# A change to a kernel

A Trainium2 kernel in Tile for eight cores. Each change is traced through the code before it is run; then its result is given, and at the end why.

## The inputs

From the reference program:

~~~python
D_MODEL = 1024
BATCH = 1
SEQ = 512
DEPTH = 1
GRID_W = 64
CTX_LEN = 256
RET_W = D_MODEL // 2
RET_HEADS = 4
RET_HEAD_DIM = RET_W // RET_HEADS
RET_CHUNK = 128
ROPE_BASE = 10000.0
ROPE_FREQS = RET_HEAD_DIM // 4
FNET_W = D_MODEL // 4
FNET_GROUPS = 4
FNET_GROUP_DIM = FNET_W // FNET_GROUPS
GMLP_W = D_MODEL // 4
GMLP_GROUPS = 4
GMLP_GROUP_DIM = GMLP_W // GMLP_GROUPS
GMLP_CHUNK = 128
N_BRANCH = 3
D_FF = 4 * D_MODEL
EPS = 1e-6
IN_W = 4 * RET_W + FNET_W + 2 * GMLP_W + N_BRANCH * D_MODEL
IN_SPLITS = (RET_W, 2 * RET_W, 3 * RET_W, 4 * RET_W, 4 * RET_W + FNET_W,
             4 * RET_W + FNET_W + GMLP_W, 4 * RET_W + FNET_W + 2 * GMLP_W)
kernel_name = "hybrid_retention_fourier_sgu_prefix_dit"
_first_inputs = setup_float32
_narrow_inputs = setup_float32
~~~

The reference program's inputs, by name, type and shape, before any split over the cores:

~~~text
x: bfloat16 [1, 512, 1024]
c: bfloat16 [1, 1024]
ctx: bfloat16 [1, 256, 1024]
c_ctx: bfloat16 [1024]
w_mod: bfloat16 [1, 1024, 6144]
b_mod: bfloat16 [1, 6144]
g_pre_mix: bfloat16 [1, 1024]
g_post_mix: bfloat16 [1, 1024]
g_pre_mlp: bfloat16 [1, 1024]
g_post_mlp: bfloat16 [1, 1024]
w_in: bfloat16 [1, 1024, 5888]
ret_decay_logit: bfloat16 [1, 2, 4]
sgu_w_s: bfloat16 [1, 4, 128, 128]
sgu_b_s: bfloat16 [1, 4, 128]
sgu_norm: bfloat16 [1, 256]
w_branch_a: bfloat16 [1, 512, 1024]
w_branch_b: bfloat16 [1, 256, 1024]
w_branch_c: bfloat16 [1, 256, 1024]
w_out: bfloat16 [1, 1024, 1024]
w_up: bfloat16 [1, 1024, 4096]
w_down: bfloat16 [1, 4096, 1024]
~~~

## The kernel

This version passes the check below.

~~~python
import numpy as np
import ml_dtypes
from concourse import mybir
import concourse.bass as bass
from concourse.masks import make_identity
BF = mybir.dt.bfloat16
F32 = mybir.dt.float32
ACT = mybir.ActivationFunctionType
ALU = mybir.AluOpType
AX = mybir.AxisListType
C8 = ("core_a", "core_b", "hbm")
GROUPS = [list(range(8))]
EPS = 1e-6
def input_shard_spec():
    ab = ("core_a", "core_b")
    return {
        "c": (None, C8),
        "c_ctx": (C8,),
        "w_mod": (None, C8, None),
        "ret_decay_logit": (None, None, ab),
        "sgu_w_s": (None, ab, None, None),
        "sgu_b_s": (None, ab, None),
        "sgu_norm": (None, ab),
        "w_branch_a": (None, None, C8),
        "w_branch_b": (None, None, C8),
        "w_branch_c": (None, None, C8),
        "w_out": (None, C8, None),
        "w_up": (None, None, C8),
        "w_down": (None, C8, None),
    }
def _tables():
    freqs = 10000.0 ** (-np.arange(32) / 32.0)
    shared = np.zeros((128, 400))
    fa = np.outer(freqs, np.arange(8))
    fb = np.outer(freqs, np.arange(64))
    for q in range(2):
        shared[64 * q:64 * q + 32, 0:8] = np.cos(fa)
        shared[64 * q:64 * q + 32, 8:16] = np.sin(fa)
        shared[64 * q + 32:64 * q + 64, 16:80] = np.cos(fb)
        shared[64 * q + 32:64 * q + 64, 80:144] = np.sin(fb)
    i = np.arange(64)
    shared[i + 64, 144 + i] = -1.0
    shared[i, 144 + i + 64] = 1.0
    jk = np.outer(i, i) * (2 * np.pi / 64)
    shared[0:64, 272:336] = np.cos(jk) / 8.0
    shared[0:64, 336:400] = -np.sin(jk) / 8.0
    per = np.zeros((2, 128, 778))
    p = np.arange(128)
    for half in range(2):
        for res in range(4):
            k = half * 256 + 4 * np.arange(64) + res
            th = (np.outer(p, k) % 512) * (2 * np.pi / 512)
            c, sn = np.cos(th) / np.sqrt(512.0), np.sin(th) / np.sqrt(512.0)
            per[half, :, res * 128:res * 128 + 128] = np.concatenate([c, sn], axis=1)
            if res == 1:
                per[half, :, 512:640] = np.concatenate([-sn, c], axis=1)
            if res == 3:
                per[half, :, 640:768] = np.concatenate([sn, -c], axis=1)
        per[half, :, 768:772] = shared[:, 4 * half:4 * half + 4]
        per[half, :, 772:776] = shared[:, 8 + 4 * half:12 + 4 * half]
        per[half, :, 776] = half * 256
    sel = np.zeros((8, 2, 128))
    for pp in range(2):
        for m in range(128):
            sel[2 * (m // 32) + pp, pp, m] = 1.0
    t = np.arange(512)
    ang = np.concatenate([np.outer(freqs, t // 64), np.outer(freqs, t % 64)], axis=0)
    ang = np.concatenate([ang, ang], axis=0)
    rope = np.concatenate([np.cos(ang), np.sin(ang)], axis=1).astype(ml_dtypes.bfloat16)
    return rope, shared[:, 144:400].astype(ml_dtypes.bfloat16), per.astype(ml_dtypes.bfloat16), sel.astype(ml_dtypes.bfloat16)
def kernel(tc, ins, outs):
    nc = tc.nc
    V, S, P, T, Y = nc.vector, nc.scalar, nc.gpsimd, nc.tensor, nc.sync
    rope_np, shared_np, per_np, sel_np = _tables()
    rope_d = nc.inline_tensor(rope_np, name="rope_tab")
    shared_d = nc.inline_tensor(shared_np, name="shared_tab")
    per_d = nc.inline_tensor(per_np, name="percore_tab")
    sel_d = nc.inline_tensor(sel_np, name="sel_tab")
    from contextlib import ExitStack
    with ExitStack() as es:
        pool = es.enter_context(tc.sbuf_pool(name="sb", bufs=1))
        psp = es.enter_context(tc.psum_pool(name="ps", bufs=8))
        es.enter_context(tc.manual_schedule())
        def sb(shape, dt, name, tag=None):
            return pool.tile(shape, dt, name=name, tag=tag or name)
        cnt = [0]
        def bank(shape=(128, 512), dt=F32):
            cnt[0] += 1
            return psp.tile(list(shape), dt, name=f"bk{cnt[0]}", tag="bk")
        def after(later, earlier, reason="pace"):
            tc.add_manual_dep(later.ins, earlier.ins.name,
                              mybir.DependencyInfo(mybir.DependencyClass.Sync, mybir.DependencyReason.DATA), reason=reason)
        R1 = sb([128, 8, 32], F32, "R1")
        R2 = sb([128, 8, 32], F32, "R2")
        G = sb([128, 8, 512], BF, "G")
        RY = [[sb([128, 8, 128], BF, f"RY{a}{i}") for i in range(2)] for a in range(2)]
        H = [[sb([128, 8, 128], BF, f"H{a}{i}") for i in range(2)] for a in range(2)]
        RV = [[sb([128, 8, 128], BF, f"RV{a}{i}") for i in range(2)] for a in range(2)]
        OG = [sb([128, 8, 256], BF, f"OG{i}") for i in range(2)]
        cc = es.enter_context(tc.collective(
            replica_groups=GROUPS, sems=17,
            shared_outs=[R1[:], R2[:], G[:]] + [t[:] for z in (RY, H, RV) for w in z for t in w] + [o[:] for o in OG]))
        sems = list(cc.sems)
        def gather(dst, src):
            s = sems.pop(0)
            inc = cc.remote_dma_broadcast_einops(dst, src, remote_sem=s, repeat="R p f -> S p R f")
            cc.wait_inc(s, inc, acquire=[dst])
        def a2a(dst, src):
            s = sems.pop(0)
            inc = cc.remote_dma_broadcast_einops(dst, src, remote_sem=s, rearrange="R p S f -> S p R f")
            cc.wait_inc(s, inc, acquire=[dst])
        cT = sb([128, 2], BF, "cT")
        xs = sb([128, 4, 1024], BF, "xs", "xs_h")
        cs = sb([128, 2, 1024], BF, "cs", "cs_h")
        wm = sb([128, 6144], BF, "wm", "wm_dd")
        wk = sb([128, 8, 128], BF, "wk")
        wv = sb([128, 8, 128], BF, "wv")
        wq = sb([128, 8, 128], BF, "wq")
        wg = sb([128, 8, 128], BF, "wg")
        wfuv = sb([128, 8, 3, 64], BF, "wfuv")
        wgt = [sb([128, 8, 128], BF, f"wgt{i}") for i in range(3)]
        per = sb([128, 778], BF, "per")
        sh = sb([128, 256], BF, "sh")
        rope = sb([128, 1024], BF, "rope")
        xo = sb([64, 1024], BF, "xo")
        wa = sb([128, 4, 128], BF, "wa")
        wbc = sb([128, 4, 128], BF, "wbc")
        wo = sb([128, 1024], BF, "wo")
        wup = sb([128, 8, 512], BF, "wup")
        wdn = sb([128, 4, 1024], BF, "wdn")
        xv = ins["x"][0].rearrange("(t p) d -> p t d", p=128)
        wupv = ins["w_up"][0].rearrange("(k p) n -> p k n", p=128)
        win = ins["w_in"][0].rearrange("(k p) n -> p k n", p=128)
        Y.dma_start(out=cT[:, 0:1], in_=ins["c"][0, :].rearrange("(p o) -> p o", o=1))
        S.dma_start(out=cT[:, 1:2], in_=ins["c_ctx"][:].rearrange("(p o) -> p o", o=1))
        wmd = S.dma_start(out=wm[:, 0:2048], in_=ins["w_mod"][0, :, 0:2048])
        S.preload_act_table_set("natural_log_exp_and_others")
        Y.dma_start(out=xs[:, 0, :], in_=xv[:, 0, :])
        for t in range(1, 4):
            Y.dma_start(out=xs[:, t, :], in_=xv[:, t, :])
        pid = Y.partition_id()
        hh = pid // 2
        half_ = pid % 2
        q_ = []
        def load(out, in_, win_=6, dep=None):
            d = Y.dma_start(out=out, in_=in_)
            if dep is not None:
                after(d, dep)
            elif len(q_) >= win_:
                after(d, q_[-win_])
            q_.append(d)
            return d
        base_b = sb([128, 1], BF, "base_b")
        Y.dma_start(out=base_b[:], in_=per_d[bass.ds(half_, 1), :, 776:777].rearrange("o p f -> p (o f)"))
        ident = sb([128, 128], BF, "ident")
        make_identity(nc, ident[:])
        vrow1 = sb([24, 128], BF, "vrow1")
        vrow2 = sb([56, 128], BF, "vrow2")
        bm = ins["b_mod"][0].rearrange("(j p) -> j p", p=128)
        P.dma_start(out=vrow1[0:16, :], in_=bm[0:16, :])
        P.dma_start(out=vrow1[16:24, :], in_=ins["g_pre_mix"][0].rearrange("(j p) -> j p", p=128))
        lgt = sb([128, 2], BF, "lgt")
        ws = sb([128, 128], BF, "ws")
        gnr = sb([128, 64], BF, "gnr")
        bsc = sb([128, 1], BF, "bsc")
        selt = sb([8, 2, 128], BF, "selt")
        def loads(first):
            load(wk[:], win[:, :, bass.ds(hh * 128 + 512, 128)], dep=first)
            load(wv[:], win[:, :, bass.ds(hh * 128 + 1024, 128)])
            load(cs[:], ins["ctx"][0].rearrange("(t p) d -> p t d", p=128))
            load(rope[:], rope_d[:])
            load(sh[:], shared_d[:])
            load(wq[:], win[:, :, bass.ds(hh * 128, 128)])
            for b_ in range(1, 4):
                load(wfuv[:, :, b_ % 3, :], win[:, :, bass.ds(hh * 64 + 2048 + 256 * (b_ % 3), 64)])
            load(wg[:], win[:, :, bass.ds(hh * 128 + 1536, 128)])
            load(ws[:], ins["sgu_w_s"][0, 0])
            load(gnr[:], ins["sgu_norm"][:].broadcast_to([128, 64]))
            load(bsc[:], ins["sgu_b_s"][0, 0].rearrange("(p o) -> p o", o=1))
            load(wgt[0][:], win[:, :, bass.ds(pid * 128 + 2816, 128)])
            for a in range(2):
                load(xo[32 * a:32 * a + 32], ins["x"][0, bass.ds(pid * 32 + 256 * a, 32), :])
            load(per[:], per_d[bass.ds(half_, 1)].rearrange("o p f -> p (o f)"))
            for i in range(1, 3):
                load(wgt[i][:], win[:, :, bass.ds(pid * 128 + 2816 + 1024 * i, 128)])
            load(wa[:], ins["w_branch_a"][0].rearrange("(k p) n -> p k n", p=128))
            load(wbc[0:64], ins["w_branch_b"][0].rearrange("(k p) n -> p k n", p=64))
            load(wbc[64:128], ins["w_branch_c"][0].rearrange("(k p) n -> p k n", p=64))
            load(selt[:], sel_d[:])
            load(vrow2[0:32, :], bm[16:48, :])
            for j, nm in enumerate(["g_post_mix", "g_pre_mlp", "g_post_mlp"]):
                load(vrow2[32 + 8 * j:40 + 8 * j, :], ins[nm][0].rearrange("(j p) -> j p", p=128))
            load(wo[:], ins["w_out"][0])
            load(wup[:, 0:4], wupv[:, 0:4])
        P.dma_start(out=lgt[:], in_=ins["ret_decay_logit"][0].rearrange("a b -> b a").broadcast_to([128, 2]))
        iot = sb([128, 640], F32, "iot", "iot_a")
        P.iota(iot[:], pattern=[[1, 640]], base=-384, channel_multiplier=-1, allow_small_or_imprecise_dtypes=True)
        wu = sb([128, 512], BF, "wu")
        V.memset(wu[:], 0.0)
        epst = sb([128, 1], F32, "epst")
        V.memset(epst[:], EPS)
        one_d = sb([128, 128], BF, "one_d")
        V.memset(one_d[:], 1.0 / 1024.0)
        one_h = sb([128, 128], BF, "one_h")
        V.memset(one_h[:], 1.0 / 128.0)
        ones = sb([128, 64], BF, "ones")
        V.memset(ones[:], 1.0)
        def rsq(out, in_, bias=None):
            if bias is None:
                S.activation(out=out, in_=in_, func=ACT.Ln)
            else:
                S.activation(out=out, in_=in_, func=ACT.Ln, bias=bias)
            S.activation(out=out, in_=out, func=ACT.Exp, scale=-0.5)
        WB = [bank()]
        def warm(n, w=512):
            for _ in range(n):
                T.matmul(WB[0][:, 0:w], lhsT=wu[:, 0:128], rhs=wu[:, 0:w], start=True, stop=True)
        vpid = V.partition_id()
        vhalf = vpid % 2
        ce = sb([128, 2], F32, "ce")
        cb = sb([128, 2], BF, "cb")
        s1 = sb([128, 32], F32, "s1")
        sA = sb([128, 6], F32, "sA")
        sB = sb([128, 6], F32, "sB")
        rr = sb([128, 6], F32, "rr")
        junk = sb([128, 512], BF, "junk")
        junk2 = sb([128, 512], BF, "junk2")
        xb = [None] * 4
        def src(t):
            return xs[:, t, :] if t < 4 else cs[:, t - 4, :]
        def squares(t):
            S.activation(out=junk[:], in_=src(t)[:, 0:512], func=ACT.Square, scale=1.0 / 32.0, accum_out=sA[:, t:t + 1])
            V.scalar_tensor_tensor(out=junk2[:], in0=src(t)[:, 512:1024], scalar=1.0 / 1024.0, in1=src(t)[:, 512:1024],
                                   op0=ALU.mult, op1=ALU.mult, accum_out=sB[:, t:t + 1])
        def rnorm(t):
            c = slice(t, t + 1)
            V.scalar_tensor_tensor(out=sA[:, c], in0=sA[:, c], scalar=EPS, in1=sB[:, c], op0=ALU.add, op1=ALU.add)
            S.activation(out=rr[:, c], in_=sA[:, c], func=ACT.Ln)
            S.activation(out=rr[:, c], in_=rr[:, c], func=ACT.Exp, scale=-0.5)
        dgr = sb([128, 2, 128], BF, "dgr")
        def dscale(t):
            V.tensor_scalar(out=dgr[:, t - 4, :], in0=ident[:], scalar1=rr[:, t:t + 1], scalar2=None, op0=ALU.mult)
        def scale_t(t, a, eng=1):
            d = src(t)[:, a * 512:a * 512 + 512]
            if eng:
                return V.tensor_scalar(out=d, in0=d, scalar1=rr[:, t:t + 1], scalar2=None, op0=ALU.mult)
            return S.activation(out=d, in_=d, func=ACT.Copy, scale=rr[:, t:t + 1])
        def trans(t):
            for k in range(8):
                T.transpose(xb[k // 2][:, k % 2, t * 128:t * 128 + 128], src(t)[:, k * 128:k * 128 + 128], ident[:])
        def stat(t0, t1):
            V.scalar_tensor_tensor(out=sA[:, t0:t1], in0=sA[:, t0:t1], scalar=EPS, in1=sB[:, t0:t1], op0=ALU.add, op1=ALU.add)
        warm(11)
        S.activation(out=ce[:], in_=cT[:], func=ACT.Exp, scale=-1.0)
        V.tensor_scalar(out=ce[:], in0=ce[:], scalar1=1.0, scalar2=None, op0=ALU.add)
        V.reciprocal(out=ce[:], in_=ce[:])
        V.tensor_tensor(out=cb[:], in0=cT[:], in1=ce[:], op=ALU.mult)
        squares(0)
        pv = bank([128, 64])
        pm = pv[:, 0:32].rearrange("p (a b) -> p a b", b=2)
        for j in range(16):
            T.matmul(pm[:, j, :], lhsT=wm[:, j * 128:j * 128 + 128], rhs=cb[:], start=True, stop=True)
        stat(0, 1)
        rsq(rr[:, 0:1], sA[:, 0:1])
        scale_t(0, 0)
        loads(scale_t(0, 1))
        S.copy(out=s1[:], in_=pv[:, 0:32])
        gather(R1[:], s1[:])
        for i in range(4):
            xb[i] = bank([128, 2, 512], BF)
        trans(0)
        squares(1)
        squares(2)
        stat(1, 3)
        rsq(rr[:, 1:3], sA[:, 1:3])
        squares(3)
        warm(7)
        T.matmul(pv[:, 32:56], lhsT=vrow1[:], rhs=ident[0:24, 0:24], start=True, stop=True)
        vT = sb([128, 80], F32, "vT")
        S.copy(out=vT[:, 0:24], in_=pv[:, 32:56])
        scale_t(1, 0)
        scale_t(1, 1)
        warm(2)
        trans(1)
        stat(3, 4)
        rsq(rr[:, 3:4], sA[:, 3:4])
        scale_t(2, 0)
        scale_t(2, 1)
        trans(2)
        scale_t(3, 0)
        scale_t(3, 1, 0)
        warm(1)
        trans(3)
        lx = sb([128, 2], F32, "lx")
        la = sb([128, 2], F32, "la")
        lg = sb([128, 2], F32, "lg")
        basef = sb([128, 1], F32, "basef")
        P.tensor_copy(out=basef[:], in_=base_b[:])
        P.tensor_scalar(out=lg[:], in0=lgt[:], scalar1=0.0, scalar2=None, op0=ALU.min)
        P.tensor_scalar(out=lx[:], in0=lg[:], scalar1=2.0, scalar2=None, op0=ALU.mult)
        P.tensor_tensor(out=lx[:], in0=lx[:], in1=lgt[:], op=ALU.subtract)
        m4 = sb([128, 4, 32], F32, "m4")
        m1 = sb([128, 32], F32, "m1")
        P.tensor_tensor(out=m4[:], in0=R1[:, 0:4, :], in1=R1[:, 4:8, :], op=ALU.add)
        P.tensor_tensor(out=m4[:, 0:2], in0=m4[:, 0:2], in1=m4[:, 2:4], op=ALU.add)
        P.tensor_tensor(out=m1[:], in0=m4[:, 0], in1=m4[:, 1], op=ALU.add)
        m1v = m1[:].rearrange("p (a b) -> p a b", b=2)
        P.tensor_tensor(out=m1v, in0=m1v, in1=vT[:, 0:16].unsqueeze(2).broadcast_to([128, 16, 2]), op=ALU.add)
        P.tensor_scalar(out=m1v[:, 8:16, :], in0=m1v[:, 8:16, :], scalar1=1.0, scalar2=None, op0=ALU.add)
        P.tensor_tensor(out=m1v[:, 8:16, :], in0=m1v[:, 8:16, :], in1=vT[:, 16:24].unsqueeze(2).broadcast_to([128, 8, 2]), op=ALU.mult)
        hT = sb([128, 8, 512], BF, "hT")
        hcT = sb([128, 8, 256], BF, "hcT")
        hq = sb([128, 8, 256], BF, "hq")
        nlg = sb([128, 1], F32, "nlg")
        bf_ = sb([128, 1], F32, "bf_")
        bb_ = sb([128, 1], F32, "bb_")
        c2 = sb([128, 1], F32, "c2")
        c3 = sb([128, 1], F32, "c3")
        S.activation(out=la[:], in_=lx[:], func=ACT.Exp)
        S.activation(out=la[:], in_=la[:], func=ACT.Ln, bias=1.0)
        P.tensor_tensor(out=lg[:], in0=lg[:], in1=la[:], op=ALU.subtract)
        P.tensor_scalar(out=nlg[:], in0=lg[:, 1:2], scalar1=-1.0, scalar2=None, op0=ALU.mult)
        P.tensor_scalar(out=bf_[:], in0=basef[:], scalar1=256.0, scalar2=lg[:, 0:1], op0=ALU.add, op1=ALU.mult)
        P.tensor_scalar(out=bb_[:], in0=basef[:], scalar1=-512.0, scalar2=nlg[:], op0=ALU.add, op1=ALU.mult)
        P.tensor_tensor(out=c2[:], in0=basef[:], in1=nlg[:], op=ALU.mult)
        P.tensor_scalar(out=c3[:], in0=basef[:], scalar1=lg[:, 0:1], scalar2=c2[:], op0=ALU.mult, op1=ALU.subtract)
        ms1 = sb([128, 640], F32, "ms1", "z0")
        P.tensor_scalar(out=ms1[:], in0=iot[:], scalar1=lg[:, 0:1], scalar2=c3[:], op0=ALU.mult, op1=ALU.add)
        def modul(dst, srcp, k, b, eng):
            if eng:
                V.tensor_scalar(out=dst, in0=srcp, scalar1=m1v[:, 8 + k, b:b + 1], scalar2=m1v[:, k, b:b + 1], op0=ALU.mult, op1=ALU.add)
            else:
                S.activation(out=dst, in_=srcp, func=ACT.Identity, scale=m1v[:, 8 + k, b:b + 1], bias=m1v[:, k, b:b + 1])
        KO = (0, 2, 1, 3, 6, 7, 4, 5)
        KC = (0, 4, 1, 5, 2, 6, 3, 7)
        for k, e in ((2, 1), (0, 0), (3, 1), (1, 0), (6, 1), (4, 0), (7, 1), (5, 1)):
            modul(hT[:, k, :], xb[k // 2][:, k % 2, :], k, 0, e)
        KT = bank()
        VB = bank([128, 4, 128])
        for k in KO:
            T.matmul(KT[:], lhsT=wk[:, k, :], rhs=hT[:, k, :], start=(k == 0), stop=(k == 5))
        for k in range(8):
            for t in range(4):
                T.matmul(VB[:, t, :], lhsT=hT[:, k, t * 128:t * 128 + 128], rhs=wv[:, k, :],
                         start=(k == 0 and t == 0), stop=(k == 7), skip_group_check=True)
        M = sb([128, 640], BF, "M")
        MC = sb([128, 384], BF, "MC")
        E1 = sb([128, 384], BF, "E1")
        E2 = sb([128, 384], BF, "E2")
        DK = 128.0 ** -0.5
        V.tensor_copy(out=hq[:], in_=hT[:, :, bass.ds(vhalf * 256, 256)])
        S.activation(out=E1[:], in_=iot[:, 256:640], func=ACT.Exp, scale=lg[:, 0:1], bias=bf_[:])
        squares(4)
        ks = sb([128, 512], BF, "ks")
        S.activation(out=ks[:], in_=KT[:], func=ACT.Copy, scale=DK)
        squares(5)
        kr = sb([128, 512], BF, "kr")
        kt = sb([128, 512], BF, "kt")
        cosf = rope[:, 0:512]
        sinf = rope[:, 512:1024]
        P.tensor_tensor(out=kr[:], in0=ks[:], in1=cosf, op=ALU.mult)
        rot = sh[:, 0:128]
        RK = bank()
        T.matmul(RK[:], lhsT=rot, rhs=ks[:], start=True, stop=True)
        ms2 = sb([128, 640], F32, "ms2", "z1")
        V.scalar_tensor_tensor(out=ms2[:], in0=iot[:], scalar=nlg[:], in1=ms1[:], op0=ALU.mult, op1=ALU.min)
        V.scalar_tensor_tensor(out=sA[:, 4:6], in0=sA[:, 4:6], scalar=EPS, in1=sB[:, 4:6], op0=ALU.add, op1=ALU.add)
        rsq(rr[:, 4:6], sA[:, 4:6])
        S.activation(out=M[:], in_=ms2[:], func=ACT.Exp, bias=c2[:])
        S.activation(out=E2[:], in_=iot[:, 256:640], func=ACT.Exp, scale=nlg[:], bias=bb_[:])
        dscale(4)
        dscale(5)
        V.tensor_tensor(out=kt[:], in0=RK[:], in1=sinf, op=ALU.mult)
        P.tensor_tensor(out=MC[:], in0=E1[:], in1=E2[:], op=ALU.add)
        P.tensor_tensor(out=kr[:], in0=kr[:], in1=kt[:], op=ALU.add)
        QB = bank([128, 256])
        for k in range(8):
            T.matmul(QB[:], lhsT=wq[:, k, :], rhs=hq[:, k, :], start=(k == 0), stop=(k == 7))
        cbk = [bank([128, 2, 256]) for _ in range(4)]
        for t in range(2):
            for k in KC:
                T.matmul(cbk[k // 2][:, k % 2, t * 128:t * 128 + 128], lhsT=src(4 + t)[:, k * 128:k * 128 + 128],
                         rhs=dgr[:, t, :], start=True, stop=True)
        qs = sb([128, 256], BF, "qs")
        S.copy(out=qs[:], in_=QB[:])
        vv = sb([128, 6, 128], BF, "vv")
        S.copy(out=vv[:, 0:4, :], in_=VB[:])
        for k in range(4):
            modul(hcT[:, k, :], cbk[k // 2][:, k % 2, :], k, 1, 0)
            modul(hcT[:, 4 + k, :], cbk[2 + k // 2][:, k % 2, :], 4 + k, 1, 1)
        RQ = bank([128, 256])
        T.matmul(RQ[:], lhsT=rot, rhs=qs[:], start=True, stop=True)
        UB = bank([128, 256])
        for c in range(2):
            for k in range(8):
                T.matmul(UB[:, 128 * c:128 + 128 * c], lhsT=hq[:, k, c * 128:c * 128 + 128],
                         rhs=wfuv[:, k, 1:3, :].rearrange("p b n -> p (b n)"), start=(k == 0), stop=(k == 7))
        qr = sb([128, 256], BF, "qr")
        qt = sb([128, 256], BF, "qt")
        uvg = sb([128, 256], F32, "uvg")
        ux = sb([128, 256], F32, "ux")
        GC = 2.0 * 0.7978845608028654
        V.tensor_tensor(out=qr[:], in0=qs[:], in1=cosf[:, bass.ds(vhalf * 256, 256)], op=ALU.mult)
        V.tensor_tensor(out=qt[:], in0=RQ[:], in1=sinf[:, bass.ds(vhalf * 256, 256)], op=ALU.mult)
        V.tensor_tensor(out=qr[:], in0=qr[:], in1=qt[:], op=ALU.add)
        V.tensor_scalar(out=ux[:], in0=UB[:], scalar1=-8.0, scalar2=None, op0=ALU.max)
        V.scalar_tensor_tensor(out=uvg[:], in0=ux[:], scalar=GC * 0.044715, in1=ux[:], op0=ALU.mult, op1=ALU.mult)
        V.scalar_tensor_tensor(out=uvg[:], in0=uvg[:], scalar=GC, in1=ux[:], op0=ALU.add, op1=ALU.mult)
        CB = bank([128, 4, 128])
        for k in KC:
            T.matmul(CB[:, 0:2, :].rearrange("p a b -> p (a b)"), lhsT=wk[:, k, :], rhs=hcT[:, k, :], start=(k == 0), stop=(k == 7),
                     skip_group_check=True)
            for t in range(2):
                T.matmul(CB[:, 2 + t, :], lhsT=hcT[:, k, t * 128:t * 128 + 128], rhs=wv[:, k, :],
                         start=False, stop=(k == 7), skip_group_check=True)
        kc = sb([128, 256], BF, "kc")
        S.activation(out=kc[:], in_=CB[:, 0:2, :].rearrange("p a b -> p (a b)"), func=ACT.Copy, scale=DK)
        S.copy(out=vv[:, 4:6, :], in_=CB[:, 2:4, :])
        pr = sb([128, 6, 256], BF, "pr")
        def scores(j2):
            b = bank([128, 2, 256])
            for jj in range(2):
                j = 2 * j2 + jj
                lhs = kr[:, j * 128:j * 128 + 128] if j < 4 else kc[:, (j - 4) * 128:(j - 4) * 128 + 128]
                T.matmul(b[:, jj, :], lhsT=lhs, rhs=qr[:], start=True, stop=True)
            return b
        def masked(j2, b):
            for jj in range(2):
                j = 2 * j2 + jj
                mk = M[:, 384 - 128 * j:640 - 128 * j] if j < 4 else MC[:, 128 - 128 * (j - 4):384 - 128 * (j - 4)]
                V.tensor_tensor(out=pr[:, j, :], in0=b[:, jj, :], in1=mk, op=ALU.mult)
        b0 = scores(0)
        b1 = scores(1)
        b2 = scores(2)
        FB = bank([128, 4, 64])
        for t in range(4):
            for k in range(8):
                T.matmul(FB[:, t, :], lhsT=hT[:, k, t * 128:t * 128 + 128], rhs=wfuv[:, k, 0, :], start=(k == 0), stop=(k == 7))
        b0s = sb([128, 2, 256], BF, "b0s")
        S.copy(out=b0s[:], in_=b0[:])
        for jj in range(2):
            P.tensor_tensor(out=pr[:, jj, :], in0=b0s[:, jj, :], in1=M[:, 384 - 128 * jj:640 - 128 * jj], op=ALU.mult)
        S.activation(out=uvg[:], in_=uvg[:], func=ACT.Exp, scale=-1.0)
        S.activation(out=uvg[:], in_=uvg[:], func=ACT.Ln, bias=1.0)
        S.activation(out=uvg[:], in_=uvg[:], func=ACT.Exp, scale=-1.0)
        masked(1, b1)
        masked(2, b2)
        fs = sb([128, 4, 64], F32, "fs")
        S.copy(out=fs[:], in_=FB[:])
        V.tensor_tensor(out=uvg[:], in0=uvg[:], in1=ux[:], op=ALU.mult)
        uv = uvg[:].rearrange("p (c x n) -> p c x n", c=2, x=2)
        sv = sb([128, 2], F32, "sv")
        for c in range(2):
            V.scalar_tensor_tensor(out=junk2[:, 0:64], in0=uv[:, c, 1, :], scalar=1.0 / 64.0, in1=uv[:, c, 1, :],
                                   op0=ALU.mult, op1=ALU.mult, accum_out=sv[:, c:c + 1])
        rsq(sv[:], sv[:], epst[:])
        fe = sb([128, 2, 64], F32, "fe")
        fd = sb([128, 2, 64], BF, "fd")
        f02 = sb([128, 2, 64], BF, "f02")
        vn = sb([128, 2, 64], BF, "vn")
        su = sb([128, 2, 64], BF, "su")
        for c in range(2):
            V.scalar_tensor_tensor(out=vn[:, c, :], in0=uv[:, c, 1, :], scalar=sv[:, c:c + 1], in1=gnr[:], op0=ALU.mult, op1=ALU.mult)
        P.tensor_tensor(out=fe[:], in0=fs[:, 0:2, :], in1=fs[:, 2:4, :], op=ALU.add)
        P.tensor_tensor(out=fd[:], in0=fs[:, 0:2, :], in1=fs[:, 2:4, :], op=ALU.subtract)
        P.tensor_tensor(out=f02[:, 0, :], in0=fe[:, 0, :], in1=fe[:, 1, :], op=ALU.add)
        P.tensor_tensor(out=f02[:, 1, :], in0=fe[:, 0, :], in1=fe[:, 1, :], op=ALU.subtract)
        wst = sb([128, 128], BF, "wst")
        bw = bank([128, 128], BF)
        T.transpose(bw[:], ws[:], ident[:])
        S.copy(out=wst[:], in_=bw[:])
        bscf = sb([128, 1], F32, "bscf")
        P.tensor_copy(out=bscf[:], in_=bsc[:])
        UG = bank([128, 256])
        for k in range(8):
            T.matmul(UG[:], lhsT=wg[:, k, :], rhs=hq[:, k, :], start=(k == 0), stop=(k == 7))
        th = sb([128, 256], F32, "th")
        gx = sb([128, 256], F32, "gx")
        V.tensor_scalar(out=gx[:], in0=UG[:], scalar1=-40.0, scalar2=None, op0=ALU.max)
        def gate_mm(b, i, k0, k1):
            for k in range(k0, k1):
                T.matmul(b[:], lhsT=wgt[i][:, k, :], rhs=hT[:, k, :], start=(k == 0), stop=(k == 7))
        OT = bank([128, 256])
        for j in range(6):
            T.matmul(OT[:], lhsT=vv[:, j, :], rhs=pr[:, j, :], start=(j == 0), stop=(j == 5))
        pk = sb([128, 512], BF, "pk")
        gate0 = bank()
        gate_mm(gate0, 0, 0, 2)
        SG = bank([128, 2, 64])
        for c in range(2):
            T.matmul(SG[:, c, :], lhsT=wst[:], rhs=vn[:, c, :], start=True, stop=True)
        osq = sb([128, 256], BF, "osq")
        S.activation(out=th[:], in_=gx[:], func=ACT.Exp, scale=-1.0)
        S.activation(out=th[:], in_=th[:], func=ACT.Ln, bias=1.0)
        S.activation(out=osq[:], in_=OT[:], func=ACT.Square)
        S.activation(out=th[:], in_=th[:], func=ACT.Exp, scale=-1.0)
        MS = bank([128, 256])
        T.matmul(MS[:], lhsT=one_h[:], rhs=osq[:], start=True, stop=True)
        FP = bank([64, 4, 128])
        T.matmul(FP[:, 1, :], lhsT=fd[:, 0, :], rhs=per[:, 128:256], start=True, stop=False)
        T.matmul(FP[:, 1, :], lhsT=fd[:, 1, :], rhs=per[:, 512:640], start=False, stop=True)
        T.matmul(FP[:, 3, :], lhsT=fd[:, 0, :], rhs=per[:, 384:512], start=True, stop=False)
        T.matmul(FP[:, 3, :], lhsT=fd[:, 1, :], rhs=per[:, 640:768], start=False, stop=True)
        T.matmul(FP[:, 0, :], lhsT=f02[:, 0, :], rhs=per[:, 0:128], start=True, stop=True)
        T.matmul(FP[:, 2, :], lhsT=f02[:, 1, :], rhs=per[:, 256:384], start=True, stop=True)
        V.tensor_tensor(out=gx[:], in0=gx[:], in1=th[:], op=ALU.mult)
        fp = sb([64, 4, 128], BF, "fp")
        S.copy(out=fp[:], in_=FP[:])
        bxo = bank([128, 8, 64], BF)
        for k in range(8):
            T.transpose(bxo[:, k, :], xo[:, k * 128:k * 128 + 128], ident[0:64, 0:64])
        xoT = sb([128, 8, 64], F32, "xoT")
        ST = bank([128, 256], BF)
        for c in range(2):
            V.scalar_tensor_tensor(out=su[:, c, :], in0=SG[:, c, :], scalar=bscf[:], in1=uv[:, c, 0, :], op0=ALU.add, op1=ALU.mult)
            T.transpose(ST[64:128, c * 128:c * 128 + 128], su[:, c, :], ident[:])
        FO = bank([64, 4, 64])
        T.matmul(FO[:], lhsT=sh[0:64, 128:192], rhs=fp[:, :, 0:64], start=True, stop=False)
        T.matmul(FO[:], lhsT=sh[0:64, 192:256], rhs=fp[:, :, 64:128], start=False, stop=True)
        gate_mm(gate0, 0, 2, 8)
        V.tensor_tensor(out=gx[:], in0=OT[:], in1=gx[:], op=ALU.mult)
        ro = sb([128, 256], F32, "ro")
        S.activation(out=ro[:], in_=MS[:], func=ACT.Ln, bias=epst[:])
        V.tensor_copy(out=pk[64:128, 256:512], in_=ST[64:128, :])
        S.activation(out=ro[:], in_=ro[:], func=ACT.Exp, scale=-0.5)
        S.copy(out=pk[0:64, 256:512].rearrange("p (j r) -> p r j", r=4), in_=FO[:])
        pkw = V.tensor_tensor(out=pk[:, 0:256], in0=gx[:], in1=ro[:], op=ALU.mult)
        S.copy(out=xoT[:], in_=bxo[:])
        gather(G[:], pk[:])
        load(wm[:, 2048:6144], ins["w_mod"][0, :, 2048:6144], dep=pkw)
        load(wup[:, 4:8], wupv[:, 4:8], dep=pkw)
        J = sb([128, 4, 32], F32, "J")
        for g in range(2):
            P.tensor_tensor(out=J[:, g, :], in0=ident[:, 64 * g:64 * g + 32], in1=ident[:, 64 * g + 32:64 * g + 64], op=ALU.add)
        P.tensor_tensor(out=J[:, 0, :], in0=J[:, 0, :], in1=J[:, 1, :], op=ALU.add)
        for g in range(1, 4):
            P.tensor_copy(out=J[:, g, :], in_=J[:, 0, :])
        gs = []
        for i in range(3):
            b = gate0 if i == 0 else bank()
            if i:
                gate_mm(b, i, 0, 8)
            g_ = sb([128, 512], BF, f"gs{i}")
            gz = sb([128, 640], F32, f"gzz{i}", ("z0", "z1", "iot_a")[i])
            for cs_ in ((slice(0, 512),) if i < 2 else (slice(0, 256), slice(256, 512))):
                V.tensor_scalar(out=gz[:, cs_], in0=b[:, cs_], scalar1=-40.0, scalar2=None, op0=ALU.max)
                S.activation(out=gz[:, cs_], in_=gz[:, cs_], func=ACT.Exp, scale=-1.0)
                S.activation(out=gz[:, cs_], in_=gz[:, cs_], func=ACT.Ln, bias=1.0)
                S.activation(out=g_[:, cs_], in_=gz[:, cs_], func=ACT.Exp, scale=-1.0)
            gs.append(g_)
        ma = sb([128, 512], BF, "ma")
        mb = sb([128, 512], BF, "mb")
        mc = sb([128, 512], BF, "mc")
        mg = sb([128, 512], BF, "mg")
        ddy = [[sb([128, 8, 4, 32], BF, f"ddy{a}{pp}") for pp in range(2)] for a in range(2)]
        s2 = sb([128, 32], F32, "s2")
        brs = []
        for a in range(2):
            BA, BB, BC = bank([128, 256]), bank([128, 256]), bank([128, 256])
            brs.append((BA, BB, BC))
            cols = slice(a * 256, a * 256 + 256)
            for h in range(4):
                T.matmul(BB[:], lhsT=wbc[0:64, h, :], rhs=G[0:64, 2 * h + a, 256:512], start=(h == 0), stop=(h == 3))
                T.matmul(BC[:], lhsT=wbc[64:128, h, :], rhs=G[64:128, 2 * h + a, 256:512], start=(h == 0), stop=(h == 3))
            for h in range(4):
                T.matmul(BA[:], lhsT=wa[:, h, :], rhs=G[:, 2 * h + a, 0:256], start=(h == 0), stop=(h == 3))
        def merge(a):
            BA, BB, BC = brs[a]
            cols = slice(a * 256, a * 256 + 256)
            V.tensor_tensor(out=mb[:, cols], in0=BB[:], in1=gs[1][:, cols], op=ALU.mult)
            V.tensor_tensor(out=ma[:, cols], in0=BA[:], in1=gs[0][:, cols], op=ALU.mult)
            V.tensor_tensor(out=mb[:, cols], in0=mb[:, cols], in1=ma[:, cols], op=ALU.add)
            V.tensor_tensor(out=mc[:, cols], in0=BC[:], in1=gs[2][:, cols], op=ALU.mult)
            V.tensor_tensor(out=mg[:, cols], in0=mb[:, cols], in1=mc[:, cols], op=ALU.add)
        def yproj(a):
            for pp in range(2):
                for q2 in range(2):
                    b = bank([128, 2, 8, 32])
                    for qq in range(2):
                        ct = 2 * (2 * q2 + qq) + pp
                        T.matmul(b[:, qq].rearrange("p s t -> p (s t)"), lhsT=wo[:, ct * 128:ct * 128 + 128], rhs=mg[:, a * 256:a * 256 + 256],
                                 start=True, stop=True)
                    dst = ddy[a][pp][:, :, 2 * q2:2 * q2 + 2, :].rearrange("p s q t -> p q s t")
                    if q2 == 0 and (a == 1 or pp == 1):
                        V.tensor_copy(out=dst, in_=b[:])
                    else:
                        yw = S.copy(out=dst, in_=b[:])
                a2a(RY[a][pp][:], ddy[a][pp][:].rearrange("p s q t -> p s (q t)"))
            return yw
        warm(3)
        merge(0)
        merge(1)
        yproj(0)
        vp2 = bank([128, 56], BF)
        T.transpose(vp2[:], vrow2[:], ident[0:56, 0:56])
        pm2 = bank([128, 32])
        for j in range(32):
            T.matmul(pm2[:, j:j + 1], lhsT=wm[:, 2048 + j * 128:2176 + j * 128], rhs=cb[:, 0:1], start=True, stop=True)
        S.copy(out=s2[:], in_=pm2[:])
        gather(R2[:], s2[:])
        s2w = yproj(1)
        S.copy(out=vT[:, 24:80], in_=vp2[:])
        m2 = sb([128, 32], F32, "m2")
        V.tensor_reduce(out=m2[:], in_=R2[:].rearrange("p r f -> p f r"), axis=AX.X, op=ALU.add)
        V.tensor_tensor(out=m2[:], in0=m2[:], in1=vT[:, 24:56], op=ALU.add)
        def nat(ap):
            return ap.rearrange("p (q b) -> p b q", b=2)
        def st(ap):
            return ap.rearrange("p (b q) -> p b q", b=2)
        gg1 = sb([128, 8], F32, "gg1")
        V.tensor_tensor(out=st(gg1[:]), in0=nat(m2[:, 0:8]), in1=nat(vT[:, 56:64]), op=ALU.mult)
        sc2 = sb([128, 8], F32, "sc2")
        V.scalar_tensor_tensor(out=st(sc2[:]), in0=nat(m2[:, 16:24]), scalar=1.0, in1=nat(vT[:, 64:72]), op0=ALU.add, op1=ALU.mult)
        sh2 = sb([128, 8], BF, "sh2")
        V.tensor_copy(out=sh2[:], in_=m2[:, 8:16])
        gg2 = sb([128, 8], BF, "gg2")
        V.tensor_tensor(out=gg2[:], in0=m2[:, 24:32], in1=vT[:, 72:80], op=ALU.mult)
        def bc_t(v, n):
            return v.unsqueeze(1).broadcast_to([128, n, 32])
        def bc_c(v):
            return v.unsqueeze(2).broadcast_to([128, v.shape[1], 32])
        def two(shape, dt, name):
            return [sb(shape, dt, f"{name}{a}") for a in range(2)]
        sq, sqx = two([128, 8, 32], BF, "sq"), two([128, 8, 32], BF, "sqx")
        yg, hx, x1b = two([128, 8, 32], BF, "yg"), two([128, 8, 32], BF, "hx"), two([128, 8, 32], BF, "x1b")
        x1 = two([128, 8, 32], F32, "x1")
        h2 = two([128, 8, 32], BF, "h2")
        re_, ry, rx = two([128, 32], F32, "re"), two([128, 32], BF, "ry"), two([128, 32], BF, "rx")
        MST = [None, None]
        ub = sb([128, 4], F32, "ub")
        grow = sb([128, 256], BF, "grow")
        ggT = sb([8, 128], BF, "ggT")
        def upbias():
            ubp = bank([128, 4])
            for f in range(4):
                for k in range(8):
                    T.matmul(ubp[:, f:f + 1], lhsT=wup[:, k, f * 128:f * 128 + 128], rhs=sh2[:, k:k + 1], start=(k == 0), stop=(k == 7))
            S.copy(out=ub[:], in_=ubp[:])
        GPB = bank([128, 512], BF)
        def gains0():
            T.transpose(GPB[0:8, 0:128], gg2[:], ident[:])
            S.copy(out=ggT[:], in_=GPB[0:8, 0:128])
        def gains1():
            GB = bank([128, 256])
            for pp in range(2):
                T.matmul(GB[:, pp * 128:pp * 128 + 128], lhsT=selt[:, pp, :], rhs=ggT[:], start=True, stop=True)
            S.copy(out=grow[:], in_=GB[:])
        def yfold(a):
            for pp in range(2):
                t4 = slice(4 * pp, 4 * pp + 4)
                YB = bank([128, 128])
                YBv = YB[:].rearrange("p (q t) -> p q t", q=4)
                for r in range(8):
                    T.matmul(YB[:], lhsT=ident[:], rhs=RY[a][pp][:, r, :], start=(r == 0), stop=(r == 7))
                S.activation(out=sq[a][:, t4, :], in_=YBv, func=ACT.Square)
                ybs.append((a, t4, YBv))
        def ygain(a):
            for a_, t4, YBv in ybs:
                if a_ == a:
                    V.tensor_tensor(out=yg[a][:, t4, :], in0=YBv, in1=bc_c(gg1[:, t4]), op=ALU.mult)
        ybs = []
        def ystat(a):
            MST[a] = bank([128, 2, 32])
            for sl in range(8):
                T.matmul(MST[a][:, 0, :], lhsT=one_d[:], rhs=sq[a][:, sl, :], start=(sl == 0), stop=(sl == 7))
        def ystat2(a):
            rsq_(MST[a][:, 0, :], ry[a], a)
        def rsq_(src_, dst, a):
            S.activation(out=re_[a][:], in_=src_, func=ACT.Ln, bias=epst[:])
            S.activation(out=dst[:], in_=re_[a][:], func=ACT.Exp, scale=-0.5)
        def resid(a):
            V.tensor_tensor(out=yg[a][:], in0=yg[a][:], in1=bc_t(ry[a][:], 8), op=ALU.mult)
            V.tensor_tensor(out=x1[a][:].rearrange("p (b q) t -> p b q t", b=2), in0=yg[a][:].rearrange("p (b q) t -> p b q t", b=2),
                            in1=xoT[:, :, 32 * a:32 * a + 32].rearrange("p (q b) t -> p b q t", b=2), op=ALU.add)
            S.activation(out=sqx[a][:], in_=x1[a][:], func=ACT.Square)
            P.tensor_copy(out=x1b[a][:], in_=x1[a][:])
            V.tensor_tensor(out=hx[a][:], in0=x1[a][:], in1=bc_c(sc2[:]), op=ALU.mult)
        def xstat(a):
            for sl in range(8):
                T.matmul(MST[a][:, 1, :], lhsT=one_d[:], rhs=sqx[a][:, sl, :], start=(sl == 0), stop=(sl == 7))
            rsq_(MST[a][:, 1, :], rx[a], a)
        def send(a):
            for pp in range(2):
                t4 = slice(4 * pp, 4 * pp + 4)
                w = V.tensor_tensor(out=h2[a][:, t4, :], in0=hx[a][:, t4, :], in1=bc_t(rx[a][:], 4), op=ALU.mult)
                gather(H[a][pp][:], h2[a][:, t4, :].rearrange("p q t -> p (q t)"))
            return w
        x1t = two([128, 256], BF, "x1t")
        def residt(a):
            XT = bank([128, 256], BF)
            for pp in range(2):
                for q in range(4):
                    T.transpose(XT[32 * q:32 * q + 32, pp * 128:pp * 128 + 128], x1b[a][:, 4 * pp + q, :], ident[:])
            V.tensor_copy(out=x1t[a][:], in_=XT[:])
        yfold(0)
        ystat(0)
        ystat2(0)
        ygain(0)
        yfold(1)
        resid(0)
        gains0()
        warm(1)
        ystat(1)
        xstat(0)
        ystat2(1)
        send(0)
        ygain(1)
        upbias()
        gains1()
        residt(0)
        resid(1)
        warm(2)
        xstat(1)
        lasth = send(1)
        residt(1)
        load(wdn[:], ins["w_down"][0].rearrange("(k p) n -> p k n", p=128), dep=lasth)
        ar = sb([128, 2, 4, 256], BF, "ar")
        aa = sb([128, 2, 4, 256], BF, "aa")
        def up(a):
            UPB = [bank([128, 2, 256]) for _ in range(2)]
            for pp in range(2):
                for q in range(4):
                    for f in range(4):
                        T.matmul(UPB[f // 2][:, f % 2, :], lhsT=wup[:, 2 * q + pp, f * 128:f * 128 + 128],
                                 rhs=H[a][pp][:, :, 32 * q:32 * q + 32], start=(pp == 0 and q == 0 and f % 2 == 0),
                                 stop=(pp == 1 and q == 3), skip_group_check=True)
            for f in range(4):
                S.activation(out=ar[:, a, f, :], in_=UPB[f // 2][:, f % 2, :], func=ACT.Relu, bias=ub[:, f:f + 1])
                V.tensor_tensor(out=aa[:, a, f, :], in0=ar[:, a, f, :], in1=ar[:, a, f, :], op=ALU.mult)
        dda = [[sb([128, 8, 4, 32], BF, f"dda{a}{pp}", f"ddy{a}{pp}") for pp in range(2)] for a in range(2)]
        ssz = sb([128, 2, 2], F32, "ssz")
        gz_ = two([128, 256], F32, "gz")
        rze = sb([128, 2], F32, "rze")
        rz = sb([128, 2], F32, "rz")
        oo = two([128, 256], BF, "oo")
        def down(a, pp, q2):
            b = bank([128, 2, 8, 32])
            for qq in range(2):
                ct = 2 * (2 * q2 + qq) + pp
                for f in range(4):
                    T.matmul(b[:, qq].rearrange("p s t -> p (s t)"), lhsT=wdn[:, f, ct * 128:ct * 128 + 128], rhs=aa[:, a, f, :],
                             start=(f == 0), stop=(f == 3))
            dst = dda[a][pp][:, :, 2 * q2:2 * q2 + 2, :].rearrange("p s q t -> p q s t")
            if q2 == 0:
                V.tensor_copy(out=dst, in_=b[:])
            else:
                S.copy(out=dst, in_=b[:])
                a2a(RV[a][pp][:], dda[a][pp][:].rearrange("p s q t -> p s (q t)"))
        def fold(a, pp):
            Y2 = bank([128, 128])
            for r in range(8):
                for q in range(4):
                    T.matmul(Y2[32 * q:32 * q + 32, :], lhsT=RV[a][pp][:, r, 32 * q:32 * q + 32], rhs=ident[:], start=(r == 0), stop=(r == 7))
            S.activation(out=junk[:, 0:128], in_=Y2[:], func=ACT.Square, scale=1.0 / 32.0, accum_out=ssz[:, a, pp:pp + 1])
            V.tensor_tensor(out=gz_[a][:, pp * 128:pp * 128 + 128], in0=Y2[:], in1=grow[:, pp * 128:pp * 128 + 128], op=ALU.mult)
        def zstat(a):
            ZB = bank([128, 1])
            for pp in range(2):
                T.matmul(ZB[:], lhsT=J[:].rearrange("p a b -> p (a b)"), rhs=ssz[:, a, pp:pp + 1], start=(pp == 0), stop=(pp == 1))
            S.activation(out=rze[:, a:a + 1], in_=ZB[:], func=ACT.Ln, bias=epst[:])
            S.activation(out=rz[:, a:a + 1], in_=rze[:, a:a + 1], func=ACT.Exp, scale=-0.5)
        def fin(a):
            V.scalar_tensor_tensor(out=oo[a][:], in0=gz_[a][:], scalar=rz[:, a:a + 1], in1=x1t[a][:], op0=ALU.mult, op1=ALU.add)
            gather(OG[a][:], oo[a][:])
            for q in range(4):
                (Y if a == 0 or q % 2 == 0 else S).dma_start(
                    out=outs[0][0, 256 * a:256 * a + 256, 256 * q:256 * q + 256].rearrange("(r t) n -> t r n", t=32),
                    in_=OG[a][32 * q:32 * q + 32])
        up(0)
        up(1)
        for pp in range(2):
            for q2 in range(2):
                down(0, pp, q2)
        down(1, 0, 0)
        down(1, 0, 1)
        fold(0, 0)
        down(1, 1, 0)
        fold(0, 1)
        down(1, 1, 1)
        zstat(0)
        fin(0)
        fold(1, 0)
        fold(1, 1)
        zstat(1)
        fin(1)
~~~

## The check

Each version is built for the chip and then run in the instruction-level simulator with its race detector on. The run must end, and the outputs must be finite and agree with the reference within bounds. A version can fail by a data race, a semaphore race, a deadlock, NaN or inf, wrong values, a read of memory that it has not written, or a refusal by the build. The simulator fills memory that was never written with NaN and refuses most reads of bytes that still belong to an earlier tile. Tile gives a tile its slot at its first write; tiles of one tag take their slots in the order in which the code first writes them, while other ready work may be reordered; a deadlock over slots is found when the kernel is built.

## Change 1, to the kernel above

~~~diff
--- before.py
+++ after.py
@@ -3,6 +3,8 @@
 from concourse import mybir
 import concourse.bass as bass
 from concourse.masks import make_identity
+from concourse.libnrt import PhysicalAddress, get_dma_mask_from_physical, logical_to_physical_core_id
+from concourse.kernels.custom_comms.operand import DstId, remote_transfer
 BF = mybir.dt.bfloat16
 F32 = mybir.dt.float32
 ACT = mybir.ActivationFunctionType
@@ -105,6 +107,22 @@
             s = sems.pop(0)
             inc = cc.remote_dma_broadcast_einops(dst, src, remote_sem=s, repeat="R p f -> S p R f")
             cc.wait_inc(s, inc, acquire=[dst])
+        def p2p(writes, engines):
+            sem = sems.pop(0)
+            for arm in tc.SwitchCoreId([mybir.EngineType.Pool], n=512):
+                me = arm.logical % 8
+                here = int(arm) % 128
+                taken, out = 0, []
+                for to, src, dst in writes(me):
+                    there = logical_to_physical_core_id(arm.logical - me + to, arm.node_id_4, trn_type="TRN2")
+                    free = get_dma_mask_from_physical(here, there) & ~taken
+                    mine = sum(1 << e for e in [e for e in range(16) if free >> e & 1][:engines])
+                    taken |= mine
+                    pa = PhysicalAddress.from_phys(there)
+                    out.append(remote_transfer(dst_ids=[DstId(rid=pa.rid, pnc=pa.pnc)], dma_engine_mask=mine,
+                                               remote_sem=sem.sem, src=src, dst=dst))
+                cc.remote_dma_fused(out)
+            return sem
         def a2a(dst, src):
             s = sems.pop(0)
             inc = cc.remote_dma_broadcast_einops(dst, src, remote_sem=s, rearrange="R p S f -> S p R f")
@@ -761,11 +779,13 @@
             S.activation(out=rz[:, a:a + 1], in_=rze[:, a:a + 1], func=ACT.Exp, scale=-0.5)
         def fin(a):
             V.scalar_tensor_tensor(out=oo[a][:], in0=gz_[a][:], scalar=rz[:, a:a + 1], in1=x1t[a][:], op0=ALU.mult, op1=ALU.add)
-            gather(OG[a][:], oo[a][:])
-            for q in range(4):
-                (Y if a == 0 or q % 2 == 0 else S).dma_start(
-                    out=outs[0][0, 256 * a:256 * a + 256, 256 * q:256 * q + 256].rearrange("(r t) n -> t r n", t=32),
-                    in_=OG[a][32 * q:32 * q + 32])
+            sem = p2p(lambda me: [(0, oo[a][:], OG[a][:, me, :])], 8)
+            cc.wait_inc(sem, 64, acquire=[OG[a][:]])
+            with tc.If(pid == 0):
+                for q in range(4):
+                    Y.dma_start(
+                        out=outs[0][0, 256 * a:256 * a + 256, 256 * q:256 * q + 256].rearrange("(r t) n -> t r n", t=32),
+                        in_=OG[a][32 * q:32 * q + 32])
         up(0)
         up(1)
         for pp in range(2):
~~~

### Trace

1. The diff in order.
 - Imports: `PhysicalAddress`, `get_dma_mask_from_physical`, `logical_to_physical_core_id`, `DstId`, `remote_transfer`.
 - New helper `p2p(writes, engines)`: pops one collective semaphore, opens a per-core switch on the Pool engine, and builds one remote transfer per tuple from `writes(me)`. It issues them with `cc.remote_dma_fused(out)` and returns the semaphore.
 - `fin(a)`: the broadcast `gather(OG[a][:], oo[a][:])` is replaced by a `p2p` with the single tuple `(0, oo[a][:], OG[a][:, me, :])` on 8 engines. Next come `cc.wait_inc(sem, 64, acquire=[OG[a][:]])` and four output DMAs inside `tc.If(pid == 0)`, all on `Y`. No pool tag, PSUM bank or tile shape changes.

2. Semaphore supply. `sems=17`. Pops: R1 1, G 1, RY 4, R2 1, H 4, RV 4, which make 15. `fin(0)` pops the 16th and `fin(1)` the 17th. Before the change the two OG gathers took the same two, so the list neither runs short nor gives one semaphore to two transfers. In `p2p` the pop lies outside the switch, so all arms name one semaphore. This closes.

3. Shapes and bytes. `oo[a]` is [128, 256] bf16. `OG[a]` is [128, 8, 256], so `OG[a][:, me, :]` is [128, 256]: me=0 covers elements 0 to 255 of each partition, me=3 covers 768 to 1023, me=7 covers 1792 to 2047. The eight senders therefore write disjoint columns and fill the tile. The readers take `OG[a][32*q:32*q+32]`, [32, 8, 256], against `"(r t) n -> t r n"` with t=32 over 256 rows, giving [32, 8, 256]. Partition 32q+t, block r maps to row 32r+t and columns 256q onward. This is the layout that the gather `"R p f -> S p R f"` produced. Values on the receiving core close.

4. Do two remote writes collide in one `OG[a]`? `fin(0)` uses OG0 and `fin(1)` uses OG1, and each tile is a `shared_outs` entry written once in the kernel. The source `oo[a]` is written once, by `V.scalar_tensor_tensor`, just ahead of the send. No second write follows it, so no overwrite is open there.

5. Who receives. In an arm, `me = arm.logical % 8`, and the loop runs once with `to = 0`. `there` is computed from `arm.logical - me + to`.
 - me=0: logical 0 − 0 + 0 = 0; core 0 writes its own block.
 - me=3: 3 − 3 + 0 = 0; the destination is core 0.
 - me=7: 7 − 7 + 0 = 0; the destination is core 0.
 Every one of the eight transfers has core 0 as its only `DstId`, with `remote_sem=sem.sem` on that destination. No transfer names any of cores 1 to 7.

6. The count on core 0. `taken` starts at 0, so `free` is the route mask, and `[:engines]` keeps at most 8 bits. The Trainium skill's DMA page says each participating engine's last descriptor is a strongly ordered +1 to the semaphore. Eight senders of eight engines give 8 × 8 = 64, which agrees with `cc.wait_inc(sem, 64, ...)` provided every mask holds at least eight engines and each posts one. The mask function's body is not printed, so that part stays open. On the natural count core 0 reaches 64 only when all eight blocks have landed.

7. The count on the other cores. Question: what raises the semaphore on core 5 to 64? `cc.wait_inc(sem, 64, acquire=[OG[a][:]])` stands after `sem = p2p(...)`, outside the `SwitchCoreId` arms, and before `with tc.If(pid == 0):`. It is traced once into the program that all eight cores run. By step 5 core 5 receives zero increments on this semaphore in `fin(0)`, and zero on the other one in `fin(1)`. In the old code the broadcast had destination S over all members of the group, so every core's semaphore rose; that is the coverage removed with the `gather` line. With 0 received and 64 awaited, the wait on cores 1 to 7 is never met.

8. Could the wait lie only with the readers, inside the conditional? The only readers of `OG[a]` are the four `Y.dma_start` lines under `tc.If(pid == 0)`. If the wait were folded into those readers, cores 1 to 7 would skip it. The body of `wait_inc` is not printed. The printed call names the tile in `acquire`, carries its own position before the `If`, and in `gather` and `a2a` it is issued directly after the transfer, before any reader exists. The printed order therefore places it on the unconditional path, and step 7 holds on that order.

9. The conditional itself. `pid` comes from `Y.partition_id()`, and the body holds only `Y` DMAs, so the register belongs to the issuing engine. The `S` share of the stores for a=1 is gone and all eight stores are on `Y`. Their DRAM destinations are disjoint in rows by `a` and in columns by `q`. On cores 1 to 7 the output is no longer written at all. Whether the check reads those copies is not printed, and it matters only if the run ends.

10. Neighbours. `fin(0)` is followed by `fold(1, 0)`, `fold(1, 1)`, `zstat(1)` and `fin(1)`. These use tensor, scalar and vector work on RV and on fresh banks and do not read OG0. They cannot supply the missing increments, since their sends use other semaphores or target core 0 again.

11. Weighing. The layout, semaphore supply and core 0 count look consistent. The certain mismatch on the printed lines is that seven cores execute a wait for 64 on a semaphore that only core 0 ever sees raised; it does not depend on schedule. Unwritten outputs on seven cores come behind it. The forecast is a hang, with the remaining doubt resting on where the unprinted `wait_inc` puts its wait.

Verdict before the run: it deadlocks (chance of passing: 17 in 100).

### Result

The version deadlocked.

~~~text
concourse.bass_interp.DeadlockException: Deadlock detected!
 Core 3 deadlocked waiting for Sem97 (barrier_Pool_Activation_PE_DVE_SP_release), sem=0 is_ge 1 in instruction I-4583
 Core 3 deadlocked waiting for Sem97 (barrier_Pool_Activation_PE_DVE_SP_release), sem=0 is_ge 1 in instruction I-4581
~~~

## Trying a fix

Step 7: the count of 64 is announced on all eight cores though only core 0 is a destination. The announcement itself executes nothing; the kernel's end waits for it, which likely holds back the release of `Sem97` (0, needs 1) that I-4583 and I-4581 await on core 3.

~~~diff
--- before.py
+++ after.py
@@ -108,5 +108,5 @@
             inc = cc.remote_dma_broadcast_einops(dst, src, remote_sem=s, repeat="R p f -> S p R f")
             cc.wait_inc(s, inc, acquire=[dst])
-        def p2p(writes, engines):
+        def p2p(writes, engines, acquire):
             sem = sems.pop(0)
             for arm in tc.SwitchCoreId([mybir.EngineType.Pool], n=512):
@@ -123,4 +123,7 @@
                                                remote_sem=sem.sem, src=src, dst=dst))
                 cc.remote_dma_fused(out)
+                senders = sum(1 for m in range(8) for w in writes(m) if w[0] == me)
+                if senders:
+                    cc.wait_inc(sem, engines * senders, acquire=acquire)
             return sem
         def a2a(dst, src):
@@ -780,6 +783,5 @@
         def fin(a):
             V.scalar_tensor_tensor(out=oo[a][:], in0=gz_[a][:], scalar=rz[:, a:a + 1], in1=x1t[a][:], op0=ALU.mult, op1=ALU.add)
-            sem = p2p(lambda me: [(0, oo[a][:], OG[a][:, me, :])], 8)
-            cc.wait_inc(sem, 64, acquire=[OG[a][:]])
+            p2p(lambda me: [(0, oo[a][:], OG[a][:, me, :])], 8, [OG[a][:]])
             with tc.If(pid == 0):
                 for q in range(4):
~~~

Only the arm with `me == 0` now announces 8 × 8 = 64; the join pads the others, so cores 1 to 7 await no remote increment. The stores after the join still wait for the 64 on core 0. Open risks are an arm without any announcement, a route mask with fewer than eight engines, and outputs left unwritten on seven cores. These leave the pass likely rather than sure. Chance of passing: 77 in 100.

The patched version passed the check.

The run confirms that 64 is the full count on core 0 in the simulator; the patched version was not run on a chip. The patch cures the fault and keeps the send to core 0 alone: the count is now announced only where senders target the arm's core. It gives up nothing of the change and adds no order. The call could also stand in that arm under a plain test of `me == 0`.

## Why change 1 failed

The rule that decides the case comes from the tools' settled behaviour: `cc.wait_inc`, called as here, only declares a count, later uses of the `acquire` buffers wait for it, and a Tile kernel waits at its end for every count so announced. Cores 1 to 7 skip the `OG[a]` stores, so for them only that last wait remains. It is a real one, so a chip would hang too (not run). Before the change, `gather` raised every core's semaphore. The messages print the barrier release that core 3 waits for and not the remote semaphore. What ties the hang to the announced count is the pass of a patch whose effect on cores 1 to 7 is that they no longer await a remote increment for that count.

The trace in hindsight. The forecast was right. Steps 5 and 7 decided it: the destinations and the missing increments hold.

Step 8 is false: "The printed order therefore places it on the unconditional path". The call executes nothing where it stands; the waits fall on the `OG[a]` readers, all inside `tc.If(pid == 0)`, and at the kernel's end, and the latter hangs the seven cores. Step 8 took the place of the call for the place of a wait.

The pass settles step 6's doubt for the simulator: core 0 reaches its count. It also settles step 9's: the patched version leaves the output unwritten on cores 1 to 7 as well.

To carry over. When a broadcast becomes a send to one core, check that each core announcing a count with `cc.wait_inc` actually receives it, because the kernel's end waits for every announced count even where no reader runs.
